# A change to a kernel

A Trainium2 kernel in raw Bass. Each change is traced through the code before it is run; then its result is given, and at the end why.

## The inputs

From the reference program:

~~~python
D_MODEL = 1024
BATCH = 1
SEQ = 256
DEPTH = 1
D_RNN = 1024
RNN_BLOCKS = 16
RNN_BLOCK = D_RNN // RNN_BLOCKS
CONV_W = 4
RGLRU_C = 8.0
N_HEADS = 8
HEAD_DIM = 64
V_DIM = 2 * HEAD_DIM
ATT_QK = N_HEADS * 2 * HEAD_DIM
ATT_V = N_HEADS * V_DIM
Q_BLOCK = 128
N_BRANCH = 2
D_IN = 2 * D_RNN + 2 * ATT_QK + ATT_V + N_BRANCH * D_MODEL
NUM_BUCKETS = 32
MAX_EXACT = NUM_BUCKETS // 2
MAX_DISTANCE = 128
N_EXPERTS = 32
TOP_K = 4
D_FF = D_MODEL
SWIGLU_LIMIT = 7.0
SWIGLU_ALPHA = 1.702
MOE_BLOCK = 128
EPS = 1e-6
NEG_INF = -1e30
kernel_name = 'hybrid_rglru_diffattn_moe_block'
_drawn_inputs = setup_inputs
def setup_inputs(seed: int = 0) -> dict:
    key = jax.random.key(seed)
    ks = jax.random.split(key, 32)
    L = DEPTH
    def nrm(k, shape, scale):
        return jax.random.normal(k, shape, jnp.float32) * scale
    a0 = jax.random.uniform(ks[9], (L, D_RNN), jnp.float32, 0.9, 0.999)
    return {
        'x': nrm(ks[0], (BATCH, SEQ, D_MODEL), 1.0),
        'norm_mix_g': 1.0 + nrm(ks[1], (L, D_MODEL), 0.05),
        'w_in': nrm(ks[2], (L, D_MODEL, D_IN), D_MODEL ** -0.5),
        'conv_w': nrm(ks[3], (L, CONV_W, D_RNN), CONV_W ** -0.5),
        'conv_b': nrm(ks[4], (L, D_RNN), 0.02),
        'w_rg_a': nrm(ks[5], (L, RNN_BLOCKS, RNN_BLOCK, RNN_BLOCK), RNN_BLOCK ** -0.5),
        'b_rg_a': nrm(ks[6], (L, RNN_BLOCKS, RNN_BLOCK), 0.02),
        'w_rg_x': nrm(ks[7], (L, RNN_BLOCKS, RNN_BLOCK, RNN_BLOCK), RNN_BLOCK ** -0.5),
        'b_rg_x': nrm(ks[8], (L, RNN_BLOCKS, RNN_BLOCK), 0.02),
        'lru_lambda': jnp.log(a0) - jnp.log1p(-a0),
        'diff_lambda_q1': nrm(ks[10], (L, HEAD_DIM), 0.1),
        'diff_lambda_k1': nrm(ks[11], (L, HEAD_DIM), 0.1),
        'diff_lambda_q2': nrm(ks[12], (L, HEAD_DIM), 0.1),
        'diff_lambda_k2': nrm(ks[13], (L, HEAD_DIM), 0.1),
        'subln_g': 1.0 + nrm(ks[14], (L, V_DIM), 0.05),
        'rel_bias_table': nrm(ks[15], (NUM_BUCKETS, N_HEADS), 0.3),
        'w_proj_rnn': nrm(ks[16], (L, D_RNN, D_MODEL), D_RNN ** -0.5),
        'w_proj_att': nrm(ks[17], (L, ATT_V, D_MODEL), ATT_V ** -0.5),
        'w_out': nrm(ks[18], (L, D_MODEL, D_MODEL), D_MODEL ** -0.5),
        'norm_ffn_g': 1.0 + nrm(ks[19], (L, D_MODEL), 0.05),
        'w_router': nrm(ks[20], (L, D_MODEL, N_EXPERTS), D_MODEL ** -0.5),
        'b_router': nrm(ks[21], (L, N_EXPERTS), 0.01),
        'w_gate_e': nrm(ks[22], (L, N_EXPERTS, D_MODEL, D_FF), D_MODEL ** -0.5),
        'b_gate_e': nrm(ks[23], (L, N_EXPERTS, D_FF), 0.02),
        'w_up_e': nrm(ks[24], (L, N_EXPERTS, D_MODEL, D_FF), D_MODEL ** -0.5),
        'b_up_e': nrm(ks[25], (L, N_EXPERTS, D_FF), 0.02),
        'w_down_e': nrm(ks[26], (L, N_EXPERTS, D_FF, D_MODEL), D_FF ** -0.5),
        'b_down_e': nrm(ks[27], (L, N_EXPERTS, D_MODEL), 0.02),
        'norm_final_g': 1.0 + nrm(ks[28], (D_MODEL,), 0.05),
    }
def setup_inputs(seed=0):
    import zlib
    import numpy as np
    out = dict(_drawn_inputs(seed))
    spreads = {}
    factors = {'b_rg_a': 20.541,
     'b_rg_x': 14.037,
     'diff_lambda_q1': 4.374,
     'b_gate_e': 6.717,
     'b_up_e': 8.0,
     'b_down_e': 6.354,
     'b_router': 2.73}
    for name, (base, spread) in spreads.items():
        noise = np.random.default_rng([zlib.crc32(name.encode()), seed]).standard_normal(out[name].shape)
        drawn = base * np.exp(spread * noise) if base else spread * noise
        out[name] = __import__('jax').numpy.asarray(drawn.astype(out[name].dtype))
    for name, factor in factors.items():
        out[name] = (out[name] * factor).astype(out[name].dtype)
    return out
~~~

## The kernel

This version passes the check below. Parts that the changes do not touch are left out, as marked.

~~~python
import math
from contextlib import ExitStack
import numpy as np
import concourse.bass as bass
from concourse import mybir
F32 = mybir.dt.float32
I32 = mybir.dt.int32
ALU = mybir.AluOpType
ACT = mybir.ActivationFunctionType
AX_X = mybir.AxisListType.X
P = 128
D = 1024
KC = D // P
T = 256
TT = T // P
H = 8
HD = 64
VD = 128
RB = 64
NBUCKET = 32
NE = 32
TOPK = 4
JB = 64
JOBS = 50
MORE = JOBS - NE
CH = 512
NQ = 2
KQ = KC // NQ
DIFFS = 384
EPS = 1e-6
NEG = -1e30
LIMIT = 7.0
SWIGLU_ALPHA = 1.702
RGLRU_C = 8.0
LAM_INIT = 0.8 - 0.6 * math.exp(-0.3 * 0)
GELU_A = 0.044715
GELU_B = math.sqrt(2.0 / math.pi)
V_CONVW, V_CONVB, V_BA, V_BX, V_LAM, V_SUB = 0, 32, 40, 48, 56, 64
NV = 65
MIX = ["xr", "v", "q", "k", "gr", "g0", "g1"]
COLUMN = {"xr": 0, "gr": D, "q": 2 * D, "k": 3 * D, "v": 4 * D, "g0": 5 * D, "g1": 6 * D}
STREAM = [(m, c) for m in MIX + ["prnn", "patt", "out"] for c in range(D // CH)]
UNITS = ([(m, c, b) for m, c in STREAM if m != "out" for b in range(2)]
         + [("out", c, t) for t in range(TT) for c in range(D // CH)])
def unit(name, n=0):
    return [i for i, (m, _, _) in enumerate(UNITS) if m == name][n]
def units_through(i):
    return max(u for u, (m, c, _) in enumerate(UNITS) if (m, c) == STREAM[i]) + 1
# ... lines 49 to 61 left out
SIGNALS = """gain_loaded gain_turned gain_ready x_loaded_0 x_loaded_1 vectors_loaded
# ... lines 63 to 72 left out
scores_done scores_ready exps_done weights_ready weights_turned weights_out head_done head_out
heads_squared heads_summed heads_ms heads_std att_ready merged mixed
unit_done unit_out projection_out
mixed_squared mixed_gained mixed_ms mixed_std mixed_inverse ffn_low ffn_high ffn_turned ffn_low_out ffn_high_out
logits_turned logits_biased logits_done top_ready route_exps mask_ready mask_turned weight_ready
weight_turned weight_out slots_ready slot_columns_done slot_columns_ready overflow_ready ends_done
jobs_ready late_columns_done job_table_ready
result_ready result_squared result_gained result_ms result_std result_inverse fin_low fin_high""".split()
JOB_SIGNALS = """selection gathered gather_out gather_turned input expert_onehot gate_done gate_clamped
sigmoid gate_ready up_done up_clamped activation weighted_selection scatter_turned scatter_ready
activation_turned activation_out down_done output_half_out output_out scattered_first scattered""".split()
def hybrid_block(nc, A, out):
    with ExitStack() as ctx:
        def sb(name, shape, dt=F32):
            return ctx.enter_context(nc.sbuf_tensor(name, shape, dt))
        def sem(name):
            return ctx.enter_context(nc.semaphore(name))
        WG = sb("w_gate_sb", [P, KC, D])
        WU = sb("w_up_sb", [P, KC, D])
        WD = sb("w_down_sb", [P, KC, D])
        wst = WD[:, :, :].rearrange("p a n -> p (a n)").rearrange("p (s k n) -> p s k n", s=2, k=KC)
        arena = sb("arena", [P, 12, 2048])
        def tile(n, a=KC, off=0, size=2048):
            return arena[:, n, off:off + size].rearrange("p (a b) -> p a b", a=a)
# ... lines 97 to 113 left out
        x2 = tile(10, TT)
        tb = tile(11)
        WG_ODD = arena[:, 0:4, :].rearrange("p a n -> p (a n)").rearrange("p (k n) -> p k n", k=KC)
# ... lines 117 to 123 left out
        junk = arena[:, 4, 1408:1408 + CH]
        gfrow = arena[:, 5, 0:D]
        brow = arena[:, 6, :].rearrange("p (m n) -> p m n", m=2)
        h2 = tile(7, TT)
# ... lines 128 to 131 left out
        g2row = arena[:, 9, 0:D]
# ... lines 133 to 136 left out
        def rt(off, *shape):
            ap = arena[:, 11, off:off + math.prod(shape)]
            return ap.rearrange("p (a b) -> p a b", a=shape[0]) if len(shape) == 2 else ap
# ... lines 140 to 150 left out
        ident = sb("ident", [P, P])
        ones = sb("ones", [P, T])
# ... lines 153 to 156 left out
        gain = sb("gain", [KC, P])
# ... lines 158 to 166 left out
        small = sb("small", [P, TT, 8])
# ... lines 168 to 172 left out
        bank = [ctx.enter_context(nc.psum_tensor(f"bank{i}", [P, 512], F32)) for i in range(8)]
        def halves(ps):
            return ps[:, :].rearrange("p (a b) -> p a b", a=2)
        def quarters(ps):
            return ps[:, :].rearrange("p (a b) -> p a b", a=4)
        head_size = P * (DIFFS + 1)
        scratch = nc.dram_tensor("bias_scratch", (H, head_size), F32, kind="Internal").ap()
        s = {n: sem(n) for n in SIGNALS}
        job = {n: sem(f"job_{n}") for n in JOB_SIGNALS}
# ... lines 182 to 185 left out
        W_EXP = {"gate": (A["w_gate_e"], WG), "gate_odd": (A["w_gate_e"], WG_ODD), "up": (A["w_up_e"], WU), "down": (A["w_down_e"], WD)}
        def broadcast(a, shape):
            return bass.AP(a.tensor, a.offset, [[0, P], [1, shape]])
        block = ctx.enter_context(nc.Block())
        @block.sync
        def _(eng):
            for t in range(TT):
                eng.dma_start(hn[:, t, :], A["x"][0, t * P:(t + 1) * P, :]).then_inc(s[f"x_loaded_{t}"], 16)
            eng.dma_start(gain[:, :], A["norm_mix_g"].rearrange("l (c p) -> (l c) p", p=P)).then_inc(s["gain_loaded"], 16)
            def chunk(i):
                m, c = STREAM[i]
                if m in COLUMN:
                    w, col = A["w_in"][0], COLUMN[m] + c * CH
                else:
                    w, col = A[{"prnn": "w_proj_rnn", "patt": "w_proj_att", "out": "w_out"}[m]][0], c * CH
                if i >= 2:
                    eng.wait_ge(s["unit_done"], units_through(i - 2))
                eng.dma_start(wst[:, i % 2], w[:, col:col + CH].rearrange("(k p) n -> p k n", p=P)
                              ).then_inc(chunk_loaded[i % 2], 16)
# ... lines 205 to 235 left out
            def expert_load(m, q, expert):
                w, place = W_EXP[m]
                rows = D // NQ
                src = w[0][expert, q * rows:(q + 1) * rows, :].rearrange("a (p k) n -> p (a k) n", p=P)
                eng.dma_start(place[:, q * KQ:(q + 1) * KQ, :], src).then_inc(loaded[m][q], 16)
            first_late = STREAM.index(("gr", 0))
            for i in range(3, len(STREAM)):
# ... lines 243 to 251 left out
                if i == STREAM.index(("prnn", 1)):
                    eng.wait_ge(s["head_done"], H)
                    for t in range(TT):
                        eng.dma_start(x2[:, t, :], A["x"][0, t * P:(t + 1) * P, :]).then_inc(s["x_again_loaded"], 16)
            eng.wait_ge(s["bias_rows_cleared"], 1)
            eng.dma_start(brow[0:NE, 0, :], A["b_gate_e"][0]).then_inc(s["bias_rows_loaded"], 16)
            eng.dma_start(brow[0:NE, 1, :], A["b_up_e"][0]).then_inc(s["bias_rows_loaded"], 16)
            eng.wait_ge(s["unit_done"], unit("patt", 3) + 1)
            eng.dma_start(g2row, broadcast(A["norm_ffn_g"], D)).then_inc(s["ffn_norm_loaded"], 16)
            eng.wait_ge(s["down_biases_cleared"], 1)
            eng.dma_start(bdrow[0:NE, :], A["b_down_e"][0]).then_inc(s["bias_rows_loaded"], 16)
            eng.wait_ge(s["unit_done"], len(UNITS))
            for q in range(NQ):
                expert_load("down", q, slice(0, 1))
            eng.dma_start(gfrow, broadcast(A["norm_final_g"], D)).then_inc(s["final_norm_loaded"], 16)
            eng.wait_ge(s["job_table_ready"], 1)
            def expert_of(n):
                e = eng.value_load(jobi[0:1, n:n + 1] if isinstance(n, int) else jobi[0:1, bass.ds(n, 1)], min_val=0, max_val=NE - 1)
                return bass.ds(e, 1)
            def matrix(place, m, expert, n, extra=0):
                for q in range(NQ):
                    if m == "down" and q == NQ - 1:
                        eng.wait_ge(job["down_done"], n + (extra + 1))
                    else:
                        signals = NQ - 1 if m == "down" else NQ
                        eng.wait_ge(used[m], n * signals + (extra * signals + q + 1))
                    expert_load(place, q, expert)
# ... lines 279 to 295 left out
            for t in range(TT):
                for half, ready in enumerate((s["fin_low"], s["fin_high"])):
                    eng.wait_ge(ready, t + 1)
                    eng.dma_start(out[0, t * P:(t + 1) * P, half * CH:(half + 1) * CH],
                                  h2[:, t, half * CH:(half + 1) * CH]).then_inc(s["out_stored"], 16)
            eng.wait_ge(s["out_stored"], 16 * 2 * TT)
        @block.gpsimd
        def _(eng):
            eng.memset(ident[:, :], 0.0).then_inc(s["identity_ready"], 1)
            eng.wait_ge(s["identity_ready"], 1)
            eng.affine_select(out=ident[:, :], in_=ident[:, :], compare_op=ALU.not_equal, fill=1.0, base=0,
                              pattern=[[-1, P]], channel_multiplier=1).then_inc(s["identity_ready"], 1)
            eng.wait_ge(s["identity_ready"], 2)
            eng.memset(rel[NBUCKET:NBUCKET + 1, :], NEG).then_inc(s["constants_ready"], 1)
            eng.wait_ge(s["constants_ready"], 1)
            eng.memset(blkd[:, :, :], 0.0).then_inc(s["block_diagonals_cleared"], 1)
            eng.wait_ge(s["block_diagonals_cleared"], 1)
            eng.memset(ones[:, :], 1.0).then_inc(s["constants_ready"], 1)
            eng.wait_ge(s["constants_ready"], 2)
            eng.iota(iota_slot[:, :].rearrange("p (a b) -> p a b", a=2), [[0, 2], [1, JB]], base=1,
                     channel_multiplier=0, allow_small_or_imprecise_dtypes=True).then_inc(s["constants_ready"], 1)
            eng.wait_ge(s["constants_ready"], 3)
            eng.iota(iota_job[:, :], [[1, JOBS]], base=0, channel_multiplier=0,
                     allow_small_or_imprecise_dtypes=True).then_inc(s["constants_ready"], 1)
            eng.wait_ge(s["constants_ready"], 4)
            eng.iota(ecol[:, :], [[1, 1]], base=0, channel_multiplier=1,
                     allow_small_or_imprecise_dtypes=True).then_inc(s["constants_ready"], 1)
            eng.wait_ge(s["constants_ready"], 5)
            eng.memset(tri[:, :], 1.0).then_inc(s["constants_ready"], 1)
            eng.wait_ge(s["constants_ready"], 6)
            eng.affine_select(out=tri[:, :], in_=tri[:, :], compare_op=ALU.is_ge, fill=0.0, base=0,
                              pattern=[[1, NE]], channel_multiplier=-1).then_inc(s["constants_ready"], 1)
            eng.wait_ge(s["constants_ready"], 7)
            eng.wait_ge(s["gates_done"], KC)
            eng.memset(qz[0][HD:P, :, :], 0.0).then_inc(s["query_zeros_ready"], 1)
            eng.wait_ge(s["query_zeros_ready"], 1)
            eng.memset(qz[1][0:HD, :, :], 0.0).then_inc(s["query_zeros_ready"], 1)
            eng.wait_ge(s["scores_ready"], H)
            eng.memset(gateT, 0.0).then_inc(s["gates_turned_cleared"], 1)
            eng.wait_ge(s["gates_turned_cleared"], 1)
            eng.wait_ge(s["unit_done"], unit("prnn", 3) + 1)
            eng.memset(brow[:, :, :], 0.0).then_inc(s["bias_rows_cleared"], 1)
            eng.wait_ge(s["bias_rows_cleared"], 1)
            eng.wait_ge(s["unit_done"], unit("patt", 3) + 1)
            eng.memset(bdrow, 0.0).then_inc(s["down_biases_cleared"], 1)
            eng.wait_ge(s["down_biases_cleared"], 1)
            eng.wait_ge(s["merged"], 4)
            eng.memset(ohj, 0.0).then_inc(s["job_tiles_cleared"], 1)
        @block.scalar
        def _(eng):
            for t in range(TT):
                eng.wait_ge(s[f"x_loaded_{t}"], 16)
                eng.activation(tile(2 + t)[:, 0:4, :].rearrange("p a b -> p (a b)"), hn[:, t, :], ACT.Square,
                               scale=D ** -0.5, accum_out=small[:, t, 0:1]).then_inc(s["x_squared"], 1)
                eng.wait_ge(s["x_ms"], t + 1)
                eng.activation(small[:, t, 3:4], small[:, t, 2:3], ACT.Sqrt).then_inc(s["x_std"], 1)
            eng.wait_ge(s["gain_ready"], 1)
            for t in range(TT):
# ... lines 354 to 358 left out
            eng.wait_ge(s["softplus_in"], 1)
            eng.activation(sp[:, 1, :], sp[:, 0, :], ACT.Exp, scale=-1.0).then_inc(s["softplus_exp"], 1)
            eng.wait_ge(s["lambda_sums_ready"], 2)
            eng.activation(lam[:, 2:4], lam[:, 0:2], ACT.Exp).then_inc(s["lambda_exps_ready"], 1)
# ... lines 363 to 408 left out
            def exps(h):
                b = h % 2
                eng.wait_ge(s["scores_ready"], h + 1)
                for n, (o, w) in enumerate(((0, 256), (256, 256), (512, 128), (640, 128))):
                    eng.activation(sc[:, b, o:o + w], sc[:, b, o:o + w], ACT.Exp, bias=st[:, b, n:n + 1],
                                   accum_out=st[:, b, 4 + n:5 + n]).then_inc(s["exps_done"], 1)
            def weights_out(h):
                if h >= 1:
                    eng.wait_ge(s["head_done"], h)
                eng.wait_ge(s["weights_turned"], h + 1)
                eng.activation(wT[:, :], bank[5][:, 0:384], ACT.Copy).then_inc(s["weights_out"], 1)
            def head_out(h):
                eng.wait_ge(s["head_done"], h + 1)
                eng.activation(oT[:, h, :], bank[6][:, 0:T], ACT.Copy
                               ).then_inc(s["head_out"], 1)
            for step in range(12):
# ... lines 425 to 431 left out
                if step == 4:
                    eng.wait_ge(s["unit_out"], unit("gr", 3) + 1)
                    eng.activation(xcT[:, :, :], xrT[:, :, :], ACT.Square).then_inc(s["gelu_square"], 1)
                if step == 7:
                    eng.wait_ge(s["gelu_in"], 1)
                    eng.activation(xcT[:, :, :], xcT[:, :, :], ACT.Tanh, scale=GELU_B).then_inc(s["gelu_tanh"], 1)
            eng.wait_ge(s["head_out"], H)
            eng.activation(osq[:, :, :], oT[:, :, :], ACT.Square).then_inc(s["heads_squared"], 1)
            eng.wait_ge(s["heads_ms"], 4)
            eng.activation(orr[:, :, :], orr[:, :, :], ACT.Sqrt).then_inc(s["heads_std"], 1)
            def squares(ready, squared, first):
                for n in range(first, first + 2):
                    t, c = divmod(n, 2)
                    eng.wait_ge(ready, n + 1)
                    if n > 0:
                        eng.wait_ge(squared, n)
                    eng.activation(junk, x2[:, t, c * CH:(c + 1) * CH], ACT.Square, scale=D ** -0.5,
                                   accum_out=small[:, t, c:c + 1]).then_inc(squared, 1)
            def norm(t, name, done):
                eng.wait_ge(s[f"{name}_ms"], t + 1)
                eng.activation(small[:, t, 3:4], small[:, t, 2:3], ACT.Sqrt).then_inc(s[f"{name}_std"], 1)
                eng.wait_ge(s[f"{name}_gained"], t + 1)
                eng.wait_ge(s[f"{name}_inverse"], t + 1)
                eng.activation(h2[:, t, CH:D], h2[:, t, CH:D], ACT.Copy, scale=small[:, t, 4:5]).then_inc(done, 1)
            def exps_of_logits(t):
                eng.wait_ge(s["top_ready"], t + 1)
                eng.activation(r_exp[:, t, :], r_log[:, t, :], ACT.Exp, bias=r_nmx[:, t:t + 1]
                               ).then_inc(s["route_exps"], 1)
            eng.wait_ge(s["merged"], 4)
            for t in range(TT):
                squares(s["mixed"], s["mixed_squared"], 2 * t)
                norm(t, "mixed", s["ffn_high"])
                if t == 1:
                    eng.activation(st[:, 0, 0:1], ones[:, 0:1], ACT.Exp)
                eng.wait_ge(s["ffn_turned"], 2 * t + 1)
                eng.activation(hfT[:, 0:4, t * P:(t + 1) * P], quarters(bank[2 + 2 * t]), ACT.Copy
                               ).then_inc(s["ffn_low_out"], 1)
# ... lines 469 to 482 left out
            def one_job(j, parity):
                eng.wait_ge(job["activation"], j + 1)
                eng.wait_ge(job["gate_clamped"], j + 1)
                eng.activation(sg, gm, ACT.Sigmoid, scale=SWIGLU_ALPHA).then_inc(job["sigmoid"], 1)
                eng.wait_ge(job["gathered"], j + 2)
                eng.activation(xg, bank[2][:, :], ACT.Copy).then_inc(job["gather_out"], 1)
                eng.wait_ge(job["gather_turned"], j + 2)
                eng.activation(xgT[1 - parity], quarters(bank[2]), ACT.Copy).then_inc(job["input"], 1)
                if parity == 0:
                    eng.wait_ge(job["scattered"], j + 1)
                eng.wait_ge(job["scatter_turned"], j + 2)
                turned = bank[3][:, 0:TT * P].rearrange("p (t n) -> p t n", t=TT)
                eng.activation(scat[0:JB, parity], turned[0:JB], ACT.Copy)
                eng.activation(scat[JB:P, 1 - parity], turned[JB:P], ACT.Copy).then_inc(job["scatter_ready"], 1)
                eng.wait_ge(job["activation_turned"], j + 2)
                eng.activation(avT, quarters(bank[1]), ACT.Copy).then_inc(job["activation_out"], 1)
                eng.wait_ge(job["down_done"], j + 1)
                eng.activation(ys[1 - parity][JB:P], bank[3][JB:P, :], ACT.Copy).then_inc(job["output_half_out"], 1)
                eng.activation(ys[parity][0:JB], bank[3][0:JB, :], ACT.Copy).then_inc(job["output_out"], 1)
            with eng.Fori(0, jobs, 2) as j:
                one_job(j, 0)
                one_job(j + 1, 1)
            eng.activation(st[:, 0, 0:1], ones[:, 0:1], ACT.Sqrt)
            for t in range(TT):
                squares(s["result_ready"], s["result_squared"], 2 * t)
                norm(t, "result", s["fin_high"])
        @block.vector
        def _(eng):
            count = [0]
            def link(ins):
                count[0] += 1
                ins.then_inc(dve_order, 1)
                eng.wait_ge(dve_order, count[0])
            for t in range(TT):
                eng.wait_ge(s["x_squared"], t + 1)
                eng.tensor_scalar(small[:, t, 2:3], small[:, t, 0:1], EPS, None, ALU.add).then_inc(s["x_ms"], 1)
                eng.wait_ge(s["x_std"], t + 1)
                link(eng.reciprocal(small[:, t, 4:5], small[:, t, 3:4]))
# ... lines 521 to 567 left out
                    def tap(w):
                        return pvT[:, V_CONVW + w * KC + c:V_CONVW + w * KC + c + 1]
# ... lines 570 to 636 left out
            def gated(u):
                m, c, b = UNITS[u]
                f = 4 * c + 2 * b
                g = iT if m == "prnn" else rT
                eng.wait_ge(s["unit_done"], u + 1)
                ins = eng.scalar_tensor_tensor(out=g[:, f:f + 2, :], in0=g[:, f:f + 2, :], scalar=1.0,
                                               in1=halves(bank[u % 2]), op0=ALU.add, op1=ALU.mult)
                ins.then_inc(s["projection_out"], 1)
                if m == "patt":
                    eng.wait_ge(s["projection_out"], u + 1 - unit("prnn"))
                    eng.tensor_tensor(iT[:, f:f + 2, :], iT[:, f:f + 2, :], rT[:, f:f + 2, :], ALU.add
                                      ).then_inc(s["merged"], 1)
# ... lines 649 to 660 left out
                                         op0=ALU.mult, op1=ALU.mult).then_inc(s["att_ready"], 1)
                if n == 1:
                    gated(unit("prnn", 2))
            for u in range(unit("prnn", 3), unit("patt", 3) + 1):
                gated(u)
            eng.wait_ge(s["x_again_loaded"], 16 * TT)
            def norm(t, name, gain, done):
                eng.tensor_tensor(h2[:, t, :], x2[:, t, :], gain, ALU.mult).then_inc(s[f"{name}_gained"], 1)
                eng.wait_ge(s[f"{name}_squared"], 2 * t + 2)
                eng.tensor_scalar(small[:, t, 2:3], small[:, t, 0:1], small[:, t, 1:2], EPS, ALU.add, ALU.add
                                  ).then_inc(s[f"{name}_ms"], 1)
                eng.wait_ge(s[f"{name}_std"], t + 1)
                eng.reciprocal(small[:, t, 4:5], small[:, t, 3:4]).then_inc(s[f"{name}_inverse"], 1)
                eng.wait_ge(s[f"{name}_inverse"], t + 1)
                eng.wait_ge(s[f"{name}_gained"], t + 1)
                eng.tensor_scalar(h2[:, t, 0:CH], h2[:, t, 0:CH], small[:, t, 4:5], None, ALU.mult).then_inc(done, 1)
            for t in range(TT):
                for c in range(2):
                    u = unit("out", 2 * t + c)
                    eng.wait_ge(s["unit_done"], u + 1)
                    part = x2[:, t, c * CH:(c + 1) * CH]
                    eng.scalar_tensor_tensor(out=part, in0=bank[u % 2][:, :], scalar=0.5, in1=part, op0=ALU.mult,
                                             op1=ALU.add).then_inc(s["mixed"], 1)
                    if (t, c) == (1, 0):
                        eng.wait_ge(s["ffn_turned"], 2)
                        eng.tensor_copy(hfT[:, 4:8, 0:P], quarters(bank[3])).then_inc(s["ffn_high_out"], 1)
                if t == 0:
                    eng.wait_ge(s["ffn_norm_loaded"], 16)
                eng.wait_ge(s["mixed"], 2 * t + 2)
                norm(t, "mixed", g2row, s["ffn_low"])
            def top(t):
                eng.wait_ge(s["logits_done"], t + 1)
                link(eng.tensor_copy(r_log[:, t, :], bank[2 + t][:, 0:NE]))
                link(eng.max(r_max[:, t, :], r_log[:, t, :]))
                eng.tensor_scalar(r_nmx[:, t:t + 1], r_max[:, t, 0:1], -1.0, None, ALU.mult
                                  ).then_inc(s["top_ready"], 1)
# ... lines 697 to 714 left out
            def logits_in(t):
                eng.wait_ge(s["logits_turned"], t + 1)
                eng.tensor_scalar(r_logT[:, t * P:(t + 1) * P], bank[6 + t][0:NE, 0:P], brt[:, 0:1], None, ALU.add
                                  ).then_inc(s["logits_biased"], 1)
# ... lines 719 to 743 left out
            def select(n):
                for t in range(TT):
                    ins = eng.tensor_scalar(sel[:, t, :], iota_slot[:, 0:JB], jcol[:, t, n], None, ALU.is_equal)
                ins.then_inc(job["selection"], 1)
            def expert_onehot(n):
                eng.tensor_scalar(ohb, ones[:, 0:JB], ohj[:, n], None, ALU.mult).then_inc(job["expert_onehot"], 1)
            eng.wait_ge(s["slot_columns_ready"], 1)
            select(slice(0, 1))
# ... lines 752 to 797 left out
                                         ).then_inc(job["activation"], 1)
                expert_onehot(bass.ds(j + 1, 1))
            eng.wait_ge(s["final_norm_loaded"], 16)
            for t in range(TT):
                for h in range(2):
                    eng.wait_ge(job["scattered_first"] if t == 0 else job["scattered"], jobs + h)
                    part = x2[:, t, h * CH:(h + 1) * CH]
                    eng.tensor_tensor(part, bank[4 + 2 * t + h][:, :], part, ALU.add).then_inc(s["result_ready"], 1)
                eng.wait_ge(s["result_ready"], 2 * t + 2)
                norm(t, "result", gfrow, s["fin_low"])
        @block.tensor
        def _(eng):
            eng.wait_ge(s["identity_ready"], 2)
            eng.wait_ge(s["gain_loaded"], 16)
            eng.transpose(bank[7][:, 0:KC], gain[:, :], ident[0:KC, 0:KC]).then_inc(s["gain_turned"], 1)
            def turn(src, t, ready, turned):
                for half in range(2):
                    eng.wait_ge(ready[half], t + 1)
                    for c in range(4):
                        f = 4 * half + c
                        ins = eng.transpose(bank[2 + 2 * t + half][:, c * P:(c + 1) * P], src[:, t, f * P:(f + 1) * P],
                                            ident[:, :])
                    ins.then_inc(turned, 1)
            for t in range(TT):
                turn(hn, t, [s["x_normed"]] * 2, s["norm_turned"])
            def product(u, rhs=None, lhsT=None, ready=None):
                m, c, b = UNITS[u]
                i = STREAM.index((m, c))
                if b == 0:
                    eng.wait_ge(chunk_loaded[i % 2], 16 * (i // 2 + 1))
                if u >= 2:
# ... lines 829 to 832 left out
                    else:
                        eng.wait_ge(s["mixed"], u - 1 - unit("out"))
                w = wst[:, i % 2]
                ps = bank[u % 2]
                if rhs is not None:
                    for n in range(2):
                        for k in range(KC):
                            if ready is not None and n == 0:
                                eng.wait_ge(*ready(k))
                            ins = eng.matmul(ps[:, n * T:(n + 1) * T], w[:, k, (2 * b + n) * P:(2 * b + n + 1) * P],
                                             rhs[:, k, :], start=(k == 0), stop=(k == KC - 1))
                else:
                    for k in range(KC):
                        if ready is not None:
                            eng.wait_ge(*ready(k))
                        ins = eng.matmul(ps[:, :], lhsT[:, k, b * P:(b + 1) * P], w[:, k, :],
                                         start=(k == 0), stop=(k == KC - 1))
                ins.then_inc(s["unit_done"], 1)
            for n in range(4):
                product(unit("xr") + n, rhs=hT, ready=None if n else lambda k: (
                    (s["norm_low_ready"], KC // 2 + k + 1) if k < KC // 2 else (s["norm_high_ready"], k + 1)))
                if n == 0:
                    eng.wait_ge(s["gain_ready"], 1)
                    eng.wait_ge(s["vectors_loaded"], 16 * 6)
                    eng.transpose(bank[7][:, 0:NV], pv[:, :], ident[0:NV, 0:NV]).then_inc(s["vectors_turned"], 1)
                    eng.wait_ge(s["constants_ready"], 1)
                    eng.wait_ge(s["rel_loaded"], 16)
# ... lines 860 to 879 left out
            def scores(h):
                if h == 0:
                    eng.wait_ge(s["unit_out"], unit("k", 3) + 1)
                if h >= 1:
                    eng.wait_ge(s["scores_ready"], h)
                for n in range(2):
                    eng.matmul(bank[2 + h % 2][:, n * T:(n + 1) * T], qz[n][:, h, P:T], kT[:, h, :],
                               start=True, stop=True)
                for n in range(2):
                    ins = eng.matmul(bank[4][:, n * P:(n + 1) * P], qz[n][:, h, 0:P], kT[:, h, 0:P], start=True, stop=True)
                ins.then_inc(s["scores_done"], 1)
            def turn_weights(h):
                eng.wait_ge(s["weights_ready"], h + 1)
                if h >= 1:
                    eng.wait_ge(s["weights_out"], h)
                eng.transpose(bank[5][:, 0:P], wm[:, 256:384], ident[:, :])
                eng.transpose(bank[5][:, P:2 * P], wm[:, 0:P], ident[:, :])
                eng.transpose(bank[5][:, 2 * P:3 * P], wm[:, P:2 * P], ident[:, :]).then_inc(s["weights_turned"], 1)
            def head(h):
                eng.wait_ge(s["weights_out"], h + 1)
                if h >= 1:
                    eng.wait_ge(s["head_out"], h)
                v = [vS[:, t, h * VD:(h + 1) * VD] for t in range(TT)]
                eng.matmul(bank[6][:, 0:P], v[0], wT[:, 0:P], start=True, stop=True)
                eng.matmul(bank[6][:, P:T], v[0], wT[:, P:T], start=True, stop=False)
                eng.matmul(bank[6][:, P:T], v[1], wT[:, T:T + P], start=False, stop=True
                           ).then_inc(s["head_done"], 1)
# ... lines 907 to 917 left out
            for n in range(4):
                eng.matmul(bank[2 + n][:, :], ones[:, 0:P], osq[:, 2 * n:2 * n + 2, :].rearrange("p a b -> p (a b)"),
                           start=True, stop=True).then_inc(s["heads_summed"], 1)
            for n in range(1, 4):
                product(unit("prnn", n), rhs=yrT)
            for n in range(4):
                product(unit("patt", n), rhs=yaT, ready=None if n else lambda k: (s["att_ready"], k // 2 + 1))
            def logits(t):
                eng.wait_ge(s["ffn_low_out"], t + 1)
                eng.wait_ge(s["ffn_high_out"], t + 1)
                for k in range(KC):
                    ins = eng.matmul(bank[6 + t][0:NE, 0:P], wr[:, k, :], hfT[:, k, t * P:(t + 1) * P],
                                     start=(k == 0), stop=(k == KC - 1))
                ins.then_inc(s["logits_turned"], 1)
            def turn_logits(t):
                eng.wait_ge(s["logits_biased"], t + 1)
                eng.transpose(bank[2 + t][:, 0:NE], r_logT[:, t * P:(t + 1) * P], ident[0:NE, 0:NE]
                              ).then_inc(s["logits_done"], 1)
            for n in range(3):
                product(unit("out", n), lhsT=iT, ready=None if n else lambda k: (s["merged"], k // 2 + 1))
            turn(h2, 0, (s["ffn_low"], s["ffn_high"]), s["ffn_turned"])
            product(unit("out", 3), lhsT=iT)
            eng.wait_ge(s["router_loaded"], 32)
            logits(0)
            turn_logits(0)
            turn(h2, 1, (s["ffn_low"], s["ffn_high"]), s["ffn_turned"])
            logits(1)
            turn_logits(1)
            def keep_warm(n):
                for _ in range(n):
                    eng.matmul(bank[7][:, 0:T], ones[:, 0:P], ones[:, :], start=True, stop=True)
            keep_warm(2)
            eng.wait_ge(s["mixed"], 4)
            for ready, src, ps, turned in (("mask_ready", r_mask, bank[0], "mask_turned"),
                                           ("weight_ready", r_gate, bank[1], "weight_turned")):
                for t in range(TT):
                    eng.wait_ge(s[ready], t + 1)
                    ins = eng.transpose(ps[0:NE, t * P:(t + 1) * P], src[:, t, :], ident[:, :])
                ins.then_inc(s[turned], 1)
            keep_warm(1)
            eng.wait_ge(s["slots_ready"], 1)
            for t in range(TT):
                ins = eng.transpose(bank[0][:, t * NE:(t + 1) * NE], slotT[:, t * P:(t + 1) * P], ident[0:NE, 0:NE])
            ins.then_inc(s["slot_columns_done"], 1)
            keep_warm(1)
            def open_sum(n):
                t, h = divmod(n, 2)
                eng.matmul(bank[4 + n][:, :], gateT[:, t * P:(t + 1) * P], bdrow[:, h * CH:(h + 1) * CH],
                           start=True, stop=True, skip_group_check=True)
            eng.wait_ge(s["overflow_ready"], 1)
            eng.wait_ge(s["constants_ready"], 7)
            eng.matmul(bank[3][0:NE, 0:1], tri[:, :], novf, start=True, stop=True)
            eng.matmul(bank[3][0:1, 1:2], ones[0:NE, 0:1], novf, start=True, stop=True).then_inc(s["ends_done"], 1)
            def pair(ps, lhsT, w, swap=0, **flags):
                for h in range(2):
                    b = h ^ swap
                    ins = eng.matmul(ps[b * JB:(b + 1) * JB, :], lhsT, w[:, h * CH:(h + 1) * CH], **flags)
                return ins
            def block_of(turned, k):
                return turned[:, k % 4, (k // 4) * JB:(k // 4 + 1) * JB]
            def gather():
                for t in range(TT):
                    ins = pair(bank[2], sel[:, t, :], h2[:, t, :], start=(t == 0), stop=(t == TT - 1))
                ins.then_inc(job["gathered"], 1)
            def every_fourth(src, c):
                return src.rearrange("s (p c) -> s c p", c=KQ)[:, c, :]
            def turn_gather():
                for c in range(4):
                    ins = eng.transpose(bank[2][:, c * P:(c + 1) * P], every_fourth(xg, c), ident[:, :])
                ins.then_inc(job["gather_turned"], 1)
            eng.sem_inc(job["scattered_first"], 1)
            eng.sem_inc(job["scattered"], 1)
            eng.sem_inc(job["scatter_turned"], 1)
            eng.sem_inc(job["activation_turned"], 1)
            keep_warm(1)
            eng.wait_ge(job["selection"], 1)
            gather()
            eng.wait_ge(s["jobs_ready"], 1)
            eng.wait_ge(s["weight_out"], 1)
            for t in range(TT):
                o = t * MORE
# ... lines 999 to 1007 left out
            turn_gather()
            def contraction(m, parity, ps, row, w, arrived, count, ready, between=None, n=None):
                for q in range(NQ):
                    eng.wait_ge(arrived[q], count)
                    for k in range(q * KQ, (q + 1) * KQ):
                        if k == KC - 2 and between is not None:
                            between()
                        ins = pair(ps, block_of(xgT[parity], k), w[:, k, :], start=(k == 0), stop=False)
                    ins.then_inc(used[m], 1)
                if n is not None:
                    eng.wait_ge(job["expert_onehot"], n)
                pair(ps, ohb, brow[:, row, :], start=False, stop=True).then_inc(job[ready], 1)
            def gate(n, parity, count, between=None):
                eng.wait_ge(job["input"], n)
                place = ("gate", "gate_odd")[parity]
                contraction("gate", parity, bank[0], 0, (WG, WG_ODD)[parity], loaded[place], count, "gate_done", between,
                            n)
            def one_job(j, parity, next_count=None):
                def turn_next():
                    eng.wait_ge(job["gather_out"], j + 2)
                    turn_gather()
                def turn_activation():
                    eng.wait_ge(job["activation"], j + 2)
                    for c in range(4):
                        ins = eng.transpose(bank[1][:, c * P:(c + 1) * P], every_fourth(av, c), ident[:, :])
                    ins.then_inc(job["activation_turned"], 1)
                eng.wait_ge(job["activation_out"], j + 1)
                contraction("up", parity, bank[1], 1, WU, loaded["up"], j * 16 + 16, "up_done", turn_next)
                eng.wait_ge(job["weighted_selection"], j + 1)
                eng.wait_ge(job["output_out"], j + 1)
                for t in range(TT):
                    ins = eng.transpose(bank[3][:, t * P:(t + 1) * P], selw[:, t, :], ident[:, :])
                ins.then_inc(job["scatter_turned"], 1)
                if next_count is not None:
                    eng.wait_ge(job["gate_clamped"], j + 1)
                    gate(j + 2, 1 - parity, next_count, turn_activation)
                else:
                    turn_activation()
                eng.wait_ge(job["activation_out"], j + 2)
                for q in range(NQ):
                    eng.wait_ge(loaded["down"][q], j * 16 + 16)
                    for k in range(q * KQ, (q + 1) * KQ):
                        ins = pair(bank[3], block_of(avT, k), WD[:, k, :], swap=parity, start=(k == 0), stop=(k == KC - 1))
                    ins.then_inc(used["down"] if q < NQ - 1 else job["down_done"], 1)
                if next_count is not None:
                    eng.wait_ge(job["input"], j + 2)
                    eng.wait_ge(job["selection"], j + 3)
                    gather()
                if parity == 1:
                    eng.wait_ge(job["scatter_ready"], j + 1)
                    eng.wait_ge(job["output_half_out"], j + 1)
                    for t in range(TT):
                        for h in range(2):
                            if (t, h) == (0, 1):
                                eng.wait_ge(job["output_out"], j + 2)
                            ins = eng.matmul(bank[4 + 2 * t + h][:, :], scat[:, h, t, :], ys[h], start=False,
                                             stop=True, skip_group_check=True)
                            ins.then_inc(job["scattered_first"] if t == 0 else job["scattered"], 1)
            eng.wait_ge(s["bias_rows_loaded"], 48)
            open_sum(0)
            open_sum(1)
            gate(1, 0, 16)
            for n in range(2, 4):
                open_sum(n)
            eng.wait_ge(job["selection"], 2)
            gather()
            eng.wait_ge(s["job_table_ready"], 1)
            last_pair = eng.value_load(jobi[0:1, JOBS + 1:JOBS + 2], min_val=NE - 2, max_val=JOBS - 4)
            with eng.Fori(0, last_pair, 2) as j:
                one_job(j, 0, j * 8 + 16)
# ... lines 1078 to 1080 left out
_INS = ["x", "norm_mix_g", "w_in", "conv_w", "conv_b", "w_rg_a", "b_rg_a", "w_rg_x", "b_rg_x", "lru_lambda",
# ... lines 1082 to 1084 left out
def kernel(**inputs):
# ... lines 1086 to 1089 left out
    for name in _INS:
        a = np.ascontiguousarray(inputs[name])
        arrays[f"in_{name}"] = a
        args[name] = nc.dram_tensor(f"in_{name}", a.shape, mybir.dt.from_np(a.dtype), kind="ExternalInput").ap()
    arrays["in_bucket_onehot"] = bucket_onehot()
    args["bucket_onehot"] = nc.dram_tensor("in_bucket_onehot", (NBUCKET + 1, DIFFS), F32, kind="ExternalInput").ap()
    result = nc.dram_tensor("out_0", (1, T, D), F32, kind="ExternalOutput").ap()
# ... lines 1097 to 1100 left out
~~~

## The check

Each version is built for the chip and then run in the instruction-level simulator with its race detector on. The run must end, and the outputs must be finite and agree with the reference within bounds. A version can fail by a data race, a semaphore race, a deadlock, NaN or inf, wrong values, a read of memory that it has not written, or a refusal by the build. The simulator fills memory that was never written with NaN and refuses most reads of bytes that still belong to an earlier tile.

## Change 1, to the kernel above

~~~diff
--- before.py
+++ after.py
@@ -77,7 +77,7 @@
 logits_turned logits_biased logits_done top_ready route_exps mask_ready mask_turned weight_ready
 weight_turned weight_out slots_ready slot_columns_done slot_columns_ready overflow_ready ends_done
 jobs_ready late_columns_done job_table_ready
-result_ready result_squared result_gained result_ms result_std result_inverse fin_low fin_high""".split()
+result_squared result_gained result_ms result_std result_inverse fin_low fin_high""".split()
 JOB_SIGNALS = """selection gathered gather_out gather_turned input expert_onehot gate_done gate_clamped
 sigmoid gate_ready up_done up_clamped activation weighted_selection scatter_turned scatter_ready
 activation_turned activation_out down_done output_half_out output_out scattered_first scattered""".split()
@@ -439,18 +439,16 @@
             eng.activation(osq[:, :, :], oT[:, :, :], ACT.Square).then_inc(s["heads_squared"], 1)
             eng.wait_ge(s["heads_ms"], 4)
             eng.activation(orr[:, :, :], orr[:, :, :], ACT.Sqrt).then_inc(s["heads_std"], 1)
-            def squares(ready, squared, first):
-                for n in range(first, first + 2):
-                    t, c = divmod(n, 2)
-                    eng.wait_ge(ready, n + 1)
-                    if n > 0:
-                        eng.wait_ge(squared, n)
-                    eng.activation(junk, x2[:, t, c * CH:(c + 1) * CH], ACT.Square, scale=D ** -0.5,
-                                   accum_out=small[:, t, c:c + 1]).then_inc(squared, 1)
-            def norm(t, name, done):
+            def square(part, n, squared):
+                t, c = divmod(n, 2)
+                if n > 0:
+                    eng.wait_ge(squared, n)
+                eng.activation(junk, part, ACT.Square, scale=D ** -0.5,
+                               accum_out=small[:, t, c:c + 1]).then_inc(squared, 1)
+            def norm(t, name, done, parts=1):
                 eng.wait_ge(s[f"{name}_ms"], t + 1)
                 eng.activation(small[:, t, 3:4], small[:, t, 2:3], ACT.Sqrt).then_inc(s[f"{name}_std"], 1)
-                eng.wait_ge(s[f"{name}_gained"], t + 1)
+                eng.wait_ge(s[f"{name}_gained"], (t + 1) * parts)
                 eng.wait_ge(s[f"{name}_inverse"], t + 1)
                 eng.activation(h2[:, t, CH:D], h2[:, t, CH:D], ACT.Copy, scale=small[:, t, 4:5]).then_inc(done, 1)
             def exps_of_logits(t):
@@ -459,7 +457,9 @@
                                ).then_inc(s["route_exps"], 1)
             eng.wait_ge(s["merged"], 4)
             for t in range(TT):
-                squares(s["mixed"], s["mixed_squared"], 2 * t)
+                for c in range(2):
+                    eng.wait_ge(s["mixed"], 2 * t + c + 1)
+                    square(x2[:, t, c * CH:(c + 1) * CH], 2 * t + c, s["mixed_squared"])
                 norm(t, "mixed", s["ffn_high"])
                 if t == 1:
                     eng.activation(st[:, 0, 0:1], ones[:, 0:1], ACT.Exp)
@@ -504,8 +504,10 @@
                 one_job(j + 1, 1)
             eng.activation(st[:, 0, 0:1], ones[:, 0:1], ACT.Sqrt)
             for t in range(TT):
-                squares(s["result_ready"], s["result_squared"], 2 * t)
-                norm(t, "result", s["fin_high"])
+                for c in range(2):
+                    eng.wait_ge(s["result_gained"], 2 * t + c + 1)
+                    square(bank[4 + 2 * t + c][:, :], 2 * t + c, s["result_squared"])
+                norm(t, "result", s["fin_high"], 2)
         @block.vector
         def _(eng):
             count = [0]
@@ -664,15 +666,14 @@
             for u in range(unit("prnn", 3), unit("patt", 3) + 1):
                 gated(u)
             eng.wait_ge(s["x_again_loaded"], 16 * TT)
-            def norm(t, name, gain, done):
-                eng.tensor_tensor(h2[:, t, :], x2[:, t, :], gain, ALU.mult).then_inc(s[f"{name}_gained"], 1)
+            def norm(t, name, done, parts=1):
                 eng.wait_ge(s[f"{name}_squared"], 2 * t + 2)
                 eng.tensor_scalar(small[:, t, 2:3], small[:, t, 0:1], small[:, t, 1:2], EPS, ALU.add, ALU.add
                                   ).then_inc(s[f"{name}_ms"], 1)
                 eng.wait_ge(s[f"{name}_std"], t + 1)
                 eng.reciprocal(small[:, t, 4:5], small[:, t, 3:4]).then_inc(s[f"{name}_inverse"], 1)
                 eng.wait_ge(s[f"{name}_inverse"], t + 1)
-                eng.wait_ge(s[f"{name}_gained"], t + 1)
+                eng.wait_ge(s[f"{name}_gained"], (t + 1) * parts)
                 eng.tensor_scalar(h2[:, t, 0:CH], h2[:, t, 0:CH], small[:, t, 4:5], None, ALU.mult).then_inc(done, 1)
             for t in range(TT):
                 for c in range(2):
@@ -687,7 +688,8 @@
                 if t == 0:
                     eng.wait_ge(s["ffn_norm_loaded"], 16)
                 eng.wait_ge(s["mixed"], 2 * t + 2)
-                norm(t, "mixed", g2row, s["ffn_low"])
+                eng.tensor_tensor(h2[:, t, :], x2[:, t, :], g2row, ALU.mult).then_inc(s["mixed_gained"], 1)
+                norm(t, "mixed", s["ffn_low"])
             def top(t):
                 eng.wait_ge(s["logits_done"], t + 1)
                 link(eng.tensor_copy(r_log[:, t, :], bank[2 + t][:, 0:NE]))
@@ -801,10 +803,10 @@
             for t in range(TT):
                 for h in range(2):
                     eng.wait_ge(job["scattered_first"] if t == 0 else job["scattered"], jobs + h)
-                    part = x2[:, t, h * CH:(h + 1) * CH]
-                    eng.tensor_tensor(part, bank[4 + 2 * t + h][:, :], part, ALU.add).then_inc(s["result_ready"], 1)
-                eng.wait_ge(s["result_ready"], 2 * t + 2)
-                norm(t, "result", gfrow, s["fin_low"])
+                    columns = slice(h * CH, (h + 1) * CH)
+                    eng.tensor_tensor(h2[:, t, columns], bank[4 + 2 * t + h][:, :], gfrow[:, columns], ALU.mult
+                                      ).then_inc(s["result_gained"], 1)
+                norm(t, "result", s["fin_low"], 2)
         @block.tensor
         def _(eng):
             eng.wait_ge(s["identity_ready"], 2)
@@ -943,27 +945,28 @@
             turn(h2, 1, (s["ffn_low"], s["ffn_high"]), s["ffn_turned"])
             logits(1)
             turn_logits(1)
-            def keep_warm(n):
-                for _ in range(n):
-                    eng.matmul(bank[7][:, 0:T], ones[:, 0:P], ones[:, :], start=True, stop=True)
-            keep_warm(2)
+            def open_sum(n):
+                t, h = divmod(n, 2)
+                eng.matmul(bank[4 + n][:, :], ident[:, :], x2[:, t, h * CH:(h + 1) * CH],
+                           start=True, stop=True, skip_group_check=True)
             eng.wait_ge(s["mixed"], 4)
+            open_sum(0)
             for ready, src, ps, turned in (("mask_ready", r_mask, bank[0], "mask_turned"),
                                            ("weight_ready", r_gate, bank[1], "weight_turned")):
                 for t in range(TT):
                     eng.wait_ge(s[ready], t + 1)
                     ins = eng.transpose(ps[0:NE, t * P:(t + 1) * P], src[:, t, :], ident[:, :])
                 ins.then_inc(s[turned], 1)
-            keep_warm(1)
+            open_sum(1)
             eng.wait_ge(s["slots_ready"], 1)
             for t in range(TT):
                 ins = eng.transpose(bank[0][:, t * NE:(t + 1) * NE], slotT[:, t * P:(t + 1) * P], ident[0:NE, 0:NE])
             ins.then_inc(s["slot_columns_done"], 1)
-            keep_warm(1)
-            def open_sum(n):
+            open_sum(2)
+            def add_biases(n):
                 t, h = divmod(n, 2)
                 eng.matmul(bank[4 + n][:, :], gateT[:, t * P:(t + 1) * P], bdrow[:, h * CH:(h + 1) * CH],
-                           start=True, stop=True, skip_group_check=True)
+                           start=False, stop=True, skip_group_check=True)
             eng.wait_ge(s["overflow_ready"], 1)
             eng.wait_ge(s["constants_ready"], 7)
             eng.matmul(bank[3][0:NE, 0:1], tri[:, :], novf, start=True, stop=True)
@@ -989,7 +992,7 @@
             eng.sem_inc(job["scattered"], 1)
             eng.sem_inc(job["scatter_turned"], 1)
             eng.sem_inc(job["activation_turned"], 1)
-            keep_warm(1)
+            open_sum(3)
             eng.wait_ge(job["selection"], 1)
             gather()
             eng.wait_ge(s["jobs_ready"], 1)
@@ -1064,11 +1067,11 @@
                                              stop=True, skip_group_check=True)
                             ins.then_inc(job["scattered_first"] if t == 0 else job["scattered"], 1)
             eng.wait_ge(s["bias_rows_loaded"], 48)
-            open_sum(0)
-            open_sum(1)
+            add_biases(0)
+            add_biases(1)
             gate(1, 0, 16)
             for n in range(2, 4):
-                open_sum(n)
+                add_biases(n)
             eng.wait_ge(job["selection"], 2)
             gather()
             eng.wait_ge(s["job_table_ready"], 1)
~~~

### Trace

1. The diff, in order.
- `SIGNALS` loses `result_ready`.
- Scalar: `squares` becomes `square(part, n, squared)`, without the ready wait. `norm` takes `parts` and waits for gained at `(t + 1) * parts`.
- Scalar, mixed loop: the wait on `mixed` and the slice of `x2` move to the caller.
- Scalar, result loop: waits on `result_gained`, squares `bank[4 + 2 * t + c]`, calls `norm(..., 2)`.
- Vector: `norm` loses its gain multiply; the mixed caller issues it. The result loop writes `h2[:, t, columns]` from a bank times `gfrow[:, columns]`, and no longer adds into `x2`.
- Tensor: `keep_warm` goes. `open_sum(n)` writes `bank[4 + n]` from `ident` and `x2`, at four early places. The old bias matmul becomes `add_biases` with `start=False`.

2. Removed names. `result_ready` had one producer (the vector add) and two printed waiters (`squares` and the vector wait before `norm`); all go. The printed calls of `keep_warm` (2, 1, 1, 1) are all replaced, and both printed calls of `squares` are rewritten. Some lines are left out, so a use there cannot be checked. Every printed use is consistent.

3. Mixed phase. The vector engine previously waited `mixed >= 2t+2`, then multiplied inside `norm`. Now `eng.tensor_tensor(h2[:, t, :], x2[:, t, :], g2row, ALU.mult)` stands after the same wait and just before `norm`. It increments `mixed_gained` once per t, and `parts=1` gives waits of 1 and 2. Scalar waits `mixed >= 2t + c + 1`, giving 1, 2, 3, 4, the old `n + 1`. The order is the same as before.

4. Is `x2` complete when tensor reads it in `open_sum(0)`? The vector engine increments `mixed` on each of four updates of `x2`, and tensor executes `eng.wait_ge(s["mixed"], 4)` directly before. All four open_sums follow it in tensor order. A late overwrite of `x2` would have spoiled the old final add as well; in the printed code the old result loop was the only writer after `mixed`, and it is removed. The new read is ordered and finds the data.

5. Are banks 4 to 7 free so early? The `turn(h2, 1, ...)` transposes use banks `2 + 2*1 + half`, that is 4 and 5. They are evacuated under `ffn_low_out` and `ffn_high_out`; the printed bank 4 evacuation is the scalar copy `quarters(bank[2 + 2 * t])`. The t=1 evacuation of bank 5 is left out. `logits(1)` waits for both signals at 2 before its matmuls, ahead of `open_sum(0)` and `open_sum(1)`. Banks 6 and 7 receive `bank[6 + t][0:NE, 0:P]` from `logits`, read by `logits_in`, which increments `logits_biased`. `turn_logits(0)` waits for 1 and `turn_logits(1)` for 2, both before any `open_sum`. The earlier readers have therefore finished.

6. Can something write banks 4 to 7 between `open_sum` and `add_biases`? Printed tensor writes there: masks to bank 0, weights to bank 1, slot columns to bank 0, `tri` and `ones` sums to bank 3, gather and its transpose to bank 2, gate to bank 0. None touches 4 to 7. The loop after `o = t * MORE` is left out and its bank is unseen. If it used one of banks 4 to 7 and another engine read it, the former `open_sum` with `start=True` would have needed a wait for that reader. The printed waits immediately before the former calls are only `bias_rows_loaded`, then those inside `gate`. That makes such a use unlikely, without proving it absent.

7. Accumulation bits. `open_sum` has `start=True`, M=128 and N=512: it clears the bank's bits on all four quadrants, overwrites every column and sets the bits. `add_biases(n)` covers the same 128 by 512 with `start=False`, so it adds. The scatter matmuls already use `start=False` and add further. The Trainium skill's PSUM page says a matmul without the first flag adds where the bit is set, and that a second first flag in the same bank would break the sum; each bank here has exactly one. The sum is x2 + biases + experts, the old final value, with `ident.T @ x2 = x2`.

8. Operand shapes. `ident[:, :]` is [128,128], and `x2[:, t, h*512:(h+1)*512]` is [128,512] fp32, at the limit of 512 columns. The output is one 2 KiB bank. `ident` was finished before the first transpose via `identity_ready >= 2`. For `add_biases`, `gateT` is covered by `weight_out >= 1`, still earlier on tensor, and `bdrow` by `bias_rows_loaded >= 48`.

9. Vector result loop. With J jobs (even), `scattered_first` starts at 1 and gets 2 per pair, ending at J+1. For (0,0) the wait J means bank 4's last matmul is done; for (0,1) J+1 covers bank 5. `scattered` does the same for banks 6 and 7. At (0,0) tensor may be writing bank 5 while vector reads bank 4, which are different banks. The operation has one PSUM input and one SBUF input, which is legal on VectorE. `gfrow` was awaited through `final_norm_loaded >= 16`.

10. Does the earlier write of `h2[:, 0, 0:512]` overtake a gather that reads `h2`? It now comes after J rather than after J+1. Every printed gather precedes the last pair's scatter in tensor order, and the TensorE page states that matmuls complete in program order. The final calls are left out, but a parity-1 job puts its gather before its scatter. The J-th count therefore follows all gathers.

11. Scalar reads of the banks. `result_gained` takes the values 1, 2, 3, 4, all from vector in order. Scalar waits 1 then squares bank 4, 2 then bank 5, 3 then bank 6, 4 then bank 7. Could vector read the same bank at that time? The increment is attached to vector's multiply, so its read of that bank has ended, and its next read is another bank. Tensor's last write was ordered before vector's read. ScalarE may read PSUM, and `junk` is [128,512] in SBUF.

12. `junk` and `small`. Squares wait `result_squared >= n` for n = 1, 2, 3, so writes of `junk` stay ordered; n = 0 had no such wait before either. Vector waits `2t + 2`, giving 2 and 4, before adding the two sums. Scale `D ** -0.5` squared gives the mean of squares of the same result.

13. Final scaling. Both engines wait `result_gained >= (t + 1) * 2`: 2 for t=0, 4 for t=1. For t=0 vector scales columns 0:512 and scalar 512:1024 after both halves are written. For t=1 the count cannot reach 4 before both t=1 products. The removed vector wait guarded only the read of the updated `x2`, which no longer exists. `fin_low` and `fin_high` still rise once per t, matching the output DMAs.

14. No fault follows from the printed lines. The riskiest new access is the early `start=True` write of banks 4 to 7. It is closed by `ffn_low_out`/`ffn_high_out` at 2 in `logits(1)` and `logits_biased` at 2 in `turn_logits(1)`. The residual doubt is the unprinted bank after `o = t * MORE`. The version is expected to pass.

Verdict before the run: it passes the check (chance of passing: 88 in 100).

### Result

The version passed the check. It also gave the right result on a Trainium2 chip.

## Why change 1 passed

A near version failed with a data race:

~~~text
PsumBankConflict: PSUM bank conflict (core 0): Activation READ(bank4) and the earlier DVE READ(bank4) both use PSUM bank 4, partitions 0-31, and nothing orders them: the earlier instruction is DVE instruction #562 and engine Activation is only synchronized with DVE instructions through #560.
Prior Instruction I-1424 : DVE TensorTensor wait:S[job_scattered_first]>=R[DVE_tmp_load_jobi_1342] out=[dt.float32@arena_set+14336:[[24576, 128], [1, 512]]] in=[dt.float32@bank4_set:[[512, 128], [1, 512]], dt.float32@arena_set+10240:[[24576, 128], [1, 512]]] op=AluOpType.mult 
[cut]
~~~

From that version to this one (the hunks that bear on the fault; 2 others are left out):

~~~diff
--- before.py
+++ after.py
@@ -446,8 +446,8 @@
                 eng.activation(junk, part, ACT.Square, scale=D ** -0.5,
                                accum_out=small[:, t, c:c + 1]).then_inc(squared, 1)
-            def norm(t, name, done):
+            def norm(t, name, done, parts=1):
                 eng.wait_ge(s[f"{name}_ms"], t + 1)
                 eng.activation(small[:, t, 3:4], small[:, t, 2:3], ACT.Sqrt).then_inc(s[f"{name}_std"], 1)
-                eng.wait_ge(s[f"{name}_gained"], t + 1)
+                eng.wait_ge(s[f"{name}_gained"], (t + 1) * parts)
                 eng.wait_ge(s[f"{name}_inverse"], t + 1)
                 eng.activation(h2[:, t, CH:D], h2[:, t, CH:D], ACT.Copy, scale=small[:, t, 4:5]).then_inc(done, 1)
@@ -506,7 +506,7 @@
             for t in range(TT):
                 for c in range(2):
-                    eng.wait_ge(job["scattered_first"] if t == 0 else job["scattered"], jobs + c)
+                    eng.wait_ge(s["result_gained"], 2 * t + c + 1)
                     square(bank[4 + 2 * t + c][:, :], 2 * t + c, s["result_squared"])
-                norm(t, "result", s["fin_high"])
+                norm(t, "result", s["fin_high"], 2)
         @block.vector
         def _(eng):
@@ -805,7 +805,7 @@
                     eng.wait_ge(job["scattered_first"] if t == 0 else job["scattered"], jobs + h)
                     columns = slice(h * CH, (h + 1) * CH)
-                    ins = eng.tensor_tensor(h2[:, t, columns], bank[4 + 2 * t + h][:, :], gfrow[:, columns], ALU.mult)
-                ins.then_inc(s["result_gained"], 1)
-                norm(t, "result", s["fin_low"])
+                    eng.tensor_tensor(h2[:, t, columns], bank[4 + 2 * t + h][:, :], gfrow[:, columns], ALU.mult
+                                      ).then_inc(s["result_gained"], 1)
+                norm(t, "result", s["fin_low"], 2)
         @block.tensor
         def _(eng):
~~~

The place most easily broken is the end of the kernel, where VectorE and ScalarE now both read banks 4 to 7: vector multiplies `bank[4 + 2 * t + h]` by `gfrow`, and scalar squares the same bank. In the passing version scalar first executes `eng.wait_ge(s["result_gained"], 2 * t + c + 1)`, and each vector multiply carries its own `.then_inc(s["result_gained"], 1)`. The values 1, 2, 3, 4 hand over banks 4, 5, 6, 7 one by one, each after vector's read of it has completed.

The near version let both engines wait on `scattered_first` or `scattered`. That orders each behind TensorE, but not against the other. Its message names the pair: an Activation read of bank 4 and the DVE TensorTensor I-1424, with "nothing orders them". Two reads are enough: the rule, in the message and on the Trainium skill's PSUM page, is that two engines on one bank and quadrant at once collide, reads against reads included.

Counting gained per half is why `norm` needs `(t + 1) * parts`, with `parts` 2. The new early accumulation also holds: one `start=True` per bank from `open_sum`, then `add_biases` and the scatter with `start=False`.

The trace in hindsight. The forecast was right, and step 11 decided it: it asked whether vector could still be reading the bank that scalar squares, and closed that with the increment attached to the multiply. Step 14 ranked the early `start=True` write of banks 4 to 7 as riskiest; the near run shows the shared read of step 11 was the place that breaks. Step 6 rested partly on left-out lines after `o = t * MORE`, and step 5 on the left-out t=1 evacuation of bank 5; the simulator pass and the right result on the chip speak against a fault there.

To carry over. When a change makes a second engine read a PSUM bank directly, check that a semaphore orders the two readers against each other for each bank; a shared wait on the producer does not, and two reads of one bank and quadrant collide.
